# A change to a kernel

A Trainium2 kernel in raw Bass. Each change is traced through the code before it is run; then its result is given, and at the end why.

## The inputs

From the reference program:

~~~python
D_MODEL = 1024
BATCH = 1
SEQ = 256
DEPTH = 1
MIX_W = D_MODEL
HEAD_DIM = 64
ATTN_W = MIX_W // 2
N_ATTN_HEADS = ATTN_W // HEAD_DIM
N_KV_HEADS = 2
KV_W = N_KV_HEADS * HEAD_DIM
WINDOW = 128
BLOCK = 128
RET_W = MIX_W - ATTN_W
N_RET_HEADS = 4
RET_HEAD_DIM = RET_W // N_RET_HEADS
RET_CHUNK = 128
IN_W = ATTN_W + 2 * KV_W + 4 * RET_W
D_FF = 2816
CONV_WIDTH = 3
RMS_EPS = 1e-6
GN_EPS = 1e-6
MASK_VALUE = -1e30
CHUNK = 64
N_HEADS_A = 4
HEAD_DIM_A = 64
WIDTH_A = N_HEADS_A * 2 * HEAD_DIM_A
Q_BLOCK = 128
N_HEADS_B = 8
HEAD_DIM_B = 64
WIDTH_B = N_HEADS_B * HEAD_DIM_B
N_PREV_CHUNKS = 8
REL_CLIP = 128
IN_COLS = 3 * WIDTH_A + 3 * WIDTH_B + 2 * D_MODEL
N_EXPERTS = 32
TOP_K = 4
D_FF_2 = 1024
SWIGLU_ALPHA = 1.702
SWIGLU_LIMIT = 7.0
EXPERT_BLOCK = 128
DEEPNORM_ALPHA = (2 * DEPTH) ** 0.25
DEEPNORM_BETA = (8 * DEPTH) ** -0.25
LN_EPS = 1e-5
_drawn_inputs = setup_inputs
def setup_inputs(seed=0):
    out = dict(first_inputs(seed))
    for name, value in second_inputs(seed + 1).items():
        if name != "x":
            out[name + "_2"] = value
    return out
def setup_inputs(seed=0):
    import zlib
    import numpy as np
    out = dict(_drawn_inputs(seed))
    spreads = {}
    factors = {'mix_post_norm': 2.766,
     'ffn_pre_norm': 2.836,
     'conv_b': 5.997,
     'ffn_post_norm': 4.146,
     'b_gate_2': 8.0,
     'lambda_q1_2': 8.0,
     'lambda_k1_2': 8.0,
     'lambda_q2_2': 64.0,
     'lambda_k2_2': 52.688,
     'subln_w_2': 7.486,
     'rel_bias_2': 8.0,
     'w_branch_b_2': 2.949,
     'ln1_b_2': 2.677,
     'b_router_2': 19.418,
     'b_exp_in_2': 26.366,
     'b_exp_out_2': 8.0,
     'ln2_b_2': 2.85}
    for name, (base, spread) in spreads.items():
        noise = np.random.default_rng([zlib.crc32(name.encode()), seed]).standard_normal(out[name].shape)
        drawn = base * np.exp(spread * noise) if base else spread * noise
        out[name] = __import__('jax').numpy.asarray(drawn.astype(out[name].dtype))
    for name, factor in factors.items():
        out[name] = (out[name] * factor).astype(out[name].dtype)
    return out
~~~

## The kernel

This version passes the check below. Parts that the changes do not touch are left out, as marked.

~~~python
from contextlib import ExitStack
import numpy as np
import concourse.bass as bass
from concourse import mybir
F32 = mybir.dt.float32
BF16 = mybir.dt.bfloat16
I32 = mybir.dt.int32
U32 = mybir.dt.uint32
F32R = mybir.dt.float32r
ALU = mybir.AluOpType
ACT = mybir.ActivationFunctionType
AX = mybir.AxisListType
P = 128
D = 1024
SEQ = 256
T = SEQ // P
KD = D // P
HEAD = 64
RET_HEADS, RET_DIM = 4, 128
F_UP = 2816
NF = F_UP // P
E = 32
FE = 1024
XS = 32
# ... lines 25 to 27 left out
SLOTS = TRIO * XS
PASSES = -(-SEQ // SLOTS)
TURNS = E + -(-SEQ * 4 // SLOTS) + 1
EARLY = 5
GROUPS = (((0, XS),), ((0, 2 * XS),), ((0, 2 * XS), (2 * XS, XS)))
HALF = 512
KEYS = P + 2 * P
NEG = -1e30
RMS_EPS, GN_EPS, LN_EPS = 1e-6, 1e-6, 1e-5
ALPHA = 2.0 ** 0.25
LAM_INIT = 0.8 - 0.6
ALIBI_HEADS, BAND_HEADS = 4, 8
# ... lines 40 to 48 left out
def tables():
# ... lines 50 to 82 left out
    alibi = np.zeros((P, ALIBI_HEADS, KEYS), np.float32)
    for h in range(ALIBI_HEADS):
        slope = 2.0 ** (-8.0 * (h + 1) / ALIBI_HEADS)
        for t, (a, n) in enumerate(((0, P), (P, SEQ))):
            q, k = np.arange(P)[:, None] + P * t, np.arange(n)[None, :]
# ... lines 88 to 98 stand in the diff
mixed_ps post_ready
hi0 hi1 hi2 hi3 lo0 lo1 lo2 lo3 step0 step1 step2 step3 hT_lo y0_hi y1_hi y0_lo y1_lo m2_hi m2_lo m2_step oD_ready
# ... lines 101 to 107 left out
def program(nc, ins, out):
    x_dram = ins["x"].rearrange("b (t p) d -> p (b t) d", p=P)
    out_dram = out.rearrange("b (t p) d -> p (b t) d", p=P)
    with ExitStack() as ctx:
# ... lines 112 to 118 left out
        def splits(*places):
            with ExitStack() as early:
                return [early.enter_context(nc.sbuf_tensor(name, [P, *shape], dt)) for name, dt, *shape in places]
# ... lines 122 to 126 left out
        big_mem = ctx.enter_context(nc.sbuf_tensor("big_mem", [P, KD * 2 * FE + KD * D], F32))
        late = ctx.enter_context(nc.sbuf_tensor("late", [P, T * D], F32))
        x = ctx.enter_context(nc.sbuf_tensor("x", [P, T, D], F32))
        def sb(name, *shape, dt=F32):
            return ctx.enter_context(nc.sbuf_tensor(name, [P, *shape], dt))
# ... lines 132 to 158 left out
        m2 = carve(big_mem, attn + [
            ("qaT", (4, SEQ)), ("kaT", (4, SEQ)), ("va", (T, HALF)), ("qbT", (4, SEQ)), ("kbT", (4, SEQ)), ("vb", (T, HALF)),
            ("gateT", (16, SEQ)), ("oD", (T, HALF)), ("oaT", (4, SEQ)), ("obT", (4, SEQ)),
            ("junk", (T, P)), ("alibi", (ALIBI_HEADS, KEYS)), ("toep", (BAND_HEADS, SEQ))])
# ... lines 163 to 174 left out
        hT = sb("hT", KD, SEQ)
        mergedT = late[:].rearrange("p (k n) -> p k n", k=KD)
        h1 = h
        last_h = late[:].rearrange("p (t d) -> p t d", t=T)
        bias_parts = moe["bias"].bitcast(BF16).rearrange("p (n z) -> p n z", z=2)[:, 0:2 * FE, 1]
        own = moe["own"].bitcast(BF16)
        aT_all = x[:].rearrange("p t d -> p (t d)")
        back_all = hT[:].rearrange("p k n -> p (k n)").rearrange("p (b n) -> p b n", n=SEQ)
        bc = sb("bc", 4, D)
# ... lines 184 to 187 left out
        lamv = sb("lamv", 4, HEAD)
        subw = sb("subw", P)
# ... lines 190 to 196 stand in the diff
        lg = sb("lg", T, E)
        lg_const = sb("lg_const", 2, E)
# ... lines 199 to 210 left out
        further = sb("further", 2, E + 1, dt=I32)
        key = sb("key", E)
# ... lines 213 to 218 stand in the diff
        tri = stay[:, TRI:TRI + P]
        ones = stay[:, ONES:ONES + P]
        ps = ctx.enter_context(nc.psum_tensor("ps", [P, 8, 512], F32))
        block = ctx.enter_context(nc.Block())
        def both(banks):
            return ps[:, banks:banks + 2, :].rearrange("p a b -> p (a b)")
# ... lines 225 to 233 stand in the diff
            bank, at = (4 + k // 4, k % 4) if t == 0 else ((6, 7, 0, 1)[k // 2], k % 2)
# ... lines 235 to 255 left out
        def _(sp):
            def load(n, src):
                if n >= 3:
                    sp.wait_ge(s[used[n - 3][0]], used[n - 3][1])
# ... lines 260 to 266 stand in the diff
            sp.dma_start(stage[88:96, 1, :], ins["ln1_g_2"][0].rearrange("(f p) -> f p", p=P)).then_inc(s["cols_in"], 16)
            sp.dma_start(stage[96:104, 1, :], ins["ln1_b_2"][0].rearrange("(f p) -> f p", p=P)).then_inc(s["cols_in"], 16)
# ... lines 269 to 298 left out
            for c in range(6):
                if 9 + c == UP + 3:
                    sp.wait_ge(s["lo2"], NF // 2)
                load(9 + c, w_rows("w_down", 4 * c, min(4, NF - 4 * c)))
# ... lines 303 to 309 stand in the diff
            load(26, w_rows("w_branch_b_2", 0, 4))
# ... lines 311 to 337 left out
            with sp.Fori(2, E) as e:
# ... lines 339 to 349 stand in the diff
                pool.wait_ge(s["hi3"], j + 1)
                nc.gpsimd.tensor_tensor(quarter(w_lo, 3), up_slot[1][:, :, 1, :], quarter(w_hi, 3).bitcast(F32), ALU.subtract).then_inc(s["lo3"], 1)
            pool.wait_ge(s["m2_lo"], 2)
            for p in range(2, 40):
                pool.wait_ge(s["m2_hi"], p + 1)
                nc.gpsimd.tensor_tensor(split_piece(w2_lo, p), piece(p), split_piece(w2_hi, p).bitcast(F32), ALU.subtract).then_inc(s["m2_lo"], 1)
            pool.wait_ge(s["branch_ps"], KD)
            nc.gpsimd.memset(moe["bias"], 0.0).then_inc(s["bias_zeroed"], 1)
            nc.gpsimd.memset(moe["gateT"], 0.0).then_inc(s["gateT_zeroed"], 1)
        @block.tensor
# ... lines 360 to 377 stand in the diff
                        last.then_inc(s["tile_ps"], 1)
# ... lines 379 to 508 left out
            def mixed(n, t, lo, hi):
                for k in range(lo, hi):
                    last = mm(ps[:, 2 * t + n, :], m1["catT"][:, k, P * t:P * (t + 1)], cols8[(6 + n) % 3][:, k, :],
                              start=(k == 0), stop=(k == KD - 1))
                return last
# ... lines 514 to 522 left out
            last.then_inc(s["proj_ps"], 1)
            landed(pe, 7)
            for t in range(T):
# ... lines 526 to 535 stand in the diff
# ... lines 536 to 538 left out
            with pe.Fori(0, NF // 2) as j:
                for u in range(2):
                    pe.wait_ge(s[f"conv{u}"], j + 1)
                    for g in range(2):
                        b = 2 * u + g
                        pe.wait_ge(s[f"lo{b}"], j + 1)
                        for k in range(KD):
                            if u == 0 and g == 0 and k % 4 == 0:
                                pe.wait_ge(s["hT_lo"], 3 * KD // 2 + k)
# ... lines 548 to 557 stand in the diff
                    mm(out_t, y_hi[:, k, tok], w_lo[:, b, col], start=False, stop=False)
                    last = mm(out_t, y_lo[:, k, tok], w_hi[:, b, col], start=False, stop=(k == NF - 1))
                return last
            for u in range(2):
                pe.wait_ge(s[f"y{u}_lo"], NF // 2)
            for k in range(NF - 4):
                pe.wait_ge(s[f"lo{k % 4}"], NF // 2 + k // 4 + 1)
                down(k, 0)
# ... lines 566 to 583 stand in the diff
                    last.then_inc(s["toep_ps"], 1)
            pe.wait_ge(s["const_ready"], 1)
# ... lines 586 to 707 left out
            def gather(lo, hi, bank=7):
                for k in range(lo, hi):
                    c = SLOTS * (k % EARLY)
                    for t in range(T):
                        last = mm(ps[:, bank, c:c + SLOTS], h1[:, t, SEQ * (k // 2) + k % 2:SEQ * (k // 2 + 1):2], moe["picks"][:, t, :], start=(t == 0), stop=(t == T - 1))
                if hi in (EARLY, KD):
                    last.then_inc(s["gather_ps"], 1)
# ... lines 715 to 784 left out
            pe.sem_inc(s["combined"], 1)
# ... lines 786 to 791 left out
            base_reg, turn_reg = pe.alloc_register("pe_base"), pe.alloc_register("pe_turn")
            pe.reg_mov(base_reg, 0)
            pe.reg_mov(turn_reg, 0)
            def one_pass(blocks, landed_all, load_next):
# ... lines 796 to 812 left out
# ... lines 813 to 823 stand in the diff
            pe.reg_mov(extra_reg, pe.value_load(further[0:1, 0, 0:1], min_val=0, max_val=TRIO - 1))
            pe.reg_mov(more_reg, pe.value_load(further[0:1, 1, 0:1], min_val=0, max_val=PASSES - 1))
# ... lines 826 to 856 left out
        def _(act):
            run = nc.scalar.activation
            act.dma_start(stage[BGATE:BGATE + 16, 0, :], ins["b_gate_2"][0].rearrange("(f p) -> f p", p=P)).then_inc(s["cols_in"], 16)
            act.dma_start(stage[0:44, 1, :], cw[88:132]).then_inc(s["cols_in"], 16)
# ... lines 861 to 886 stand in the diff
                    if k % each == each - 1:
                        last.then_inc(s["tile_hi"], 1)
            def tile_high2(t):
                for q in range(2):
                    act.wait_ge(s["tile_ps"], 6 + 2 * t + q + 1)
                    run(hT2_hi[:, 4 * q:4 * q + 4, P * t:P * (t + 1)], ps[:, 4 + 2 * t + q, :].rearrange("p (k n) -> p k n", k=4),
                        ACT.Copy).then_inc(s["tile_hi"], 1)
# ... lines 894 to 911 left out
            def values(u):
                b = 4 + 2 * (u % 2)
                act.wait_ge(s["pv_ps"], u + 1)
                if u < 4:
                    run(m1["catT"][:, u, :], ps[:, b, 0:SEQ], ACT.Copy).then_inc(s["pv_out"], 1)
                elif u < 8:
                    head = m2["oD"][:, :, P * (u - 4):P * (u - 3)]
# ... lines 919 to 925 stand in the diff
                if lo <= j - 2 < hi:
# ... lines 927 to 929 left out
                if lo <= j < hi and with_exps:
# ... lines 931 to 938 stand in the diff
            copied(2, two(m1["qT"], 2), ps[:, 1, :])
            act.wait_ge(s["rows_ready"], 1)
            act.dma_start(rows_dram, rows[0:BAND_HEADS, :]).then_inc(s["rows_out"], 16)
# ... lines 942 to 951 left out
            for t in range(T):
                act.wait_ge(s["proj_ps"], 10 + t)
                run(m1["gate"][:, t, :], ps[:, t, :], ACT.Silu).then_inc(s["proj_act"], 1)
            attend(4, 0, 4)
            copied(12, m1["qrT"].rearrange("p a b -> p (a b)"), both(2))
# ... lines 957 to 963 stand in the diff
                u, g = b // 2, b % 2
                act.wait_ge(s[f"up{u}_in"], 32 * j + 32)
                if not isinstance(j, int):
                    act.wait_ge(s[f"step{b}"], j)
                run(quarter(w_hi, b), up_slot[u][:, :, g, :], ACT.Copy).then_inc(s[f"hi{b}"], 1)
# ... lines 969 to 982 stand in the diff
                act.wait_ge(s[f"y{u}"], j + 1)
                for g in range(2):
                    f = 2 * j + u + NF * g
                    last = run(ff["conv"][:, u, g, :], ps[:, 4 + u, SEQ * g:SEQ * (g + 1)], ACT.Identity,
                               bias=cols[:, bass.ds(CBIAS + f, 1)], scale=cols[:, bass.ds(TAP2 + f, 1)])
# ... lines 988 to 1021 left out
            def high(p):
                if p >= 40:
                    return
                if p % 4 == 0:
                    landed(act, 15 + p // 4)
                if p > W2:
                    act.wait_ge(s["m2_step"], p - W2 + 1)
                run(split_piece(w2_hi, p), piece(p), ACT.Copy).then_inc(s["m2_hi"], 1)
            def toep_half(i):
                act.wait_ge(s["toep_ps"], i + 1)
# ... lines 1032 to 1051 stand in the diff
                p = 4 * (n - 15)
# ... lines 1053 to 1088 left out
            for g in range(4):
# ... lines 1090 to 1096 stand in the diff
            for i in range(2):
                for g in range(2):
                    c = KD * g + 4 * i
                    v = m2["gateT"][:, c:c + 4, :].rearrange("p a b -> p (a b)")
                    run(v, v, ACT.Sigmoid).then_inc(s["gates_ready"], 1)
            nc.scalar.preload_act_table(ACT.Sqrt)
            def raw_hT(t, half):
# ... lines 1104 to 1114 stand in the diff
            nc.scalar.preload_act_table(ACT.Exp)
# ... lines 1116 to 1121 left out
            def part(name, at, m):
# ... lines 1123 to 1136 left out
            base_reg, turn_reg = act.alloc_register("act_base"), act.alloc_register("act_turn")
# ... lines 1138 to 1159 left out
            with act.Fori(0, E) as e:
# ... lines 1161 to 1174 left out
                    act.nop()
# ... lines 1176 to 1187 stand in the diff
                dve.wait_ge(chain, links[0])
            def dve_hT(scale):
                for k in (2, 3, 6, 7):
# ... lines 1191 to 1198 stand in the diff
                                           hT_hi[:, k, tok].bitcast(F32), ALU.mult, ALU.subtract).then_inc(s["hT_lo"], 1)
            def tile_low2(t):
                for q in range(2):
                    dve.wait_ge(s["tile_hi"], 6 + 2 * t + q + 1)
# ... lines 1203 to 1244 stand in the diff
                us = usum[:, u, :].rearrange("p (i m t) -> p i m t", i=4, m=2)
                dve.wait_ge(s["scores_ps"], u + 1)
                raw = ps[:, b:b + 2, 0:KEYS]
                if u < 8:
                    bias = m1["tab"][:, MASK1:MASK1 + KEYS] if u < 4 else m2["alibi"][:, u - 4, :]
# ... lines 1250 to 1267 left out
                halves = ((0, P), (P, KEYS))
# ... lines 1269 to 1273 left out
                else:
                    for t, (a, z) in enumerate(halves):
# ... lines 1276 to 1284 stand in the diff
                        last = v.scalar_tensor_tensor(v_head, v_head, r[:, 2 * hd + t:2 * hd + t + 1], subw[:], ALU.mult, ALU.mult)
                last.then_inc(s["oD_ready"], 1)
# ... lines 1287 to 1294 stand in the diff
            dve_hT(PRE1)
            dve.wait_ge(s["proj_ps"], 3)
            v.tensor_copy(m1["kva"], both(2)[:, 0:3 * SEQ]).then_inc(s["kva_ready"], 1)
# ... lines 1298 to 1320 left out
            for r in range(2):
                b = 4 + 2 * r
                dve.wait_ge(s["inner_ps"], r + 1)
# ... lines 1324 to 1330 stand in the diff
                for i in range(4):
                    last = v.bn_stats(bn[:, 6 * i:6 * i + 6], ps[:, b, P * i:P * (i + 1)])
# ... lines 1333 to 1343 stand in the diff
                                           mv[:, 2 * i:2 * i + 1], mv[:, 2 * i + 1:2 * i + 2], ALU.subtract, ALU.mult)
# ... lines 1345 to 1357 left out
            for a in range(2):
                last = v.tensor_reduce(lg_const[:, a, :], weighted[:, a].rearrange("p k e -> p e k"), AX.X, ALU.add)
# ... lines 1360 to 1374 stand in the diff
                dve.sem_inc(s[f"y{u}"], 1)
# ... lines 1376 to 1396 left out
            def y_low(j, u):
                place = lambda parts: parts[:, bass.ds(2 * j + u, 1), :].rearrange("p a b -> p (a b)")
# ... lines 1399 to 1416 left out
            def low(p):
# ... lines 1418 to 1429 stand in the diff
                link(v.tensor_tensor(lamv[:, 2 * i, :], lamv[:, 2 * i, :], lamv[:, 2 * i + 1, :], ALU.mult))
# ... lines 1431 to 1451 left out
            for n in range(3):
                r = slice(E, 2 * E) if n == 0 else slice(2 * E, 3 * E)
                if n == 2:
# ... lines 1455 to 1465 stand in the diff
            link(v.tensor_tensor(lg_const[:, 1, :], lg_const[:, 1, :], brow[:], ALU.add))
# ... lines 1467 to 1596 left out
            with dve.Fori(0, E) as e:
# ... lines 1598 to 1622 left out
# ... lines 1623 to 1629 stand in the diff
        "ln1_b_2", "w_router_2", "b_router_2", "w_exp_in_2", "b_exp_in_2", "w_exp_out_2", "b_exp_out_2", "ln2_g_2", "ln2_b_2"]
def kernel(**inputs):
# ... lines 1632 to 1634 left out
    arrays, ins = {}, {}
    given = {n: np.ascontiguousarray(inputs[n]) for n in _INS}
    for name, a in list(given.items()) + list(tables().items()):
        arrays["in_" + name] = a
        ins[name] = nc.dram_tensor("in_" + name, a.shape, F32, kind="ExternalInput").ap()
# ... lines 1640 to 1643 left out
~~~

## The check

Each version is built for the chip and then run in the instruction-level simulator with its race detector on. The run must end, and the outputs must be finite and agree with the reference within bounds. A version can fail by a data race, a semaphore race, a deadlock, NaN or inf, wrong values, a read of memory that it has not written, or a refusal by the build. The simulator fills memory that was never written with NaN and refuses most reads of bytes that still belong to an earlier tile.

## Change 1, to the kernel above

~~~diff
--- before.py
+++ after.py
@@ -88,11 +88,11 @@
             alibi[:, h, a:a + n] = np.where(k // 64 <= q // 64, -slope * np.abs(q - k), NEG)
     return {"tab_stay": stay, "tab_mix1": t1, "tab_alibi": alibi}
 EVENTS = """
-x_in tab_stay_in tab1_in cols_in small_in router_in tab2_in rows_in rows_out toep_in toep_ps toep_ready ln12_in bias_in
+x0_in x1_in tab_stay_in tab1_in cols_in small_in router_in tab2_in rows_in rows_out toep_in toep_ps toep_ready ln12_in bias_in
 slot0_in slot1_in slot2_in up0_in up1_in
 own_act own_dve square_ready root_ready
 sq_done h_ready cols_ps cols_ready hT_ps hT_act hT_dve
-h_tile tile_ps tile_hi ffn_ps
+h_tile h_tile_act inv_ready mean_ready eps_ready act_chain tile_ps tile_hi ffn_ps
 proj_ps proj_act kva_ready
 scores_ps biased exps_done probs_ready turn_ps turn_ev pv_ps pv_out
 rot_ready inner_ps decay_ready ret_ps ret_ready
@@ -190,7 +190,8 @@
         brow = sb("brow", E)
         router = sb("router", KD, E)
         rows = sb("rows", ROW)
-        stat = sb("stat", 64)
+        stat = sb("stat", 80)
+        eps = sb("eps", 2)
         bn = sb("bn", 32)
         usum = sb("usum", 12, 16)
         lam = sb("lam", 8)
@@ -213,6 +214,7 @@
         rank = sb("rank", E)
         turns = sb("turns", E + 1)
         order = sb("order", E + 1, dt=I32)
+        MIX_SQ, POST_SQ, FFN_SQ, CENTRED, TOTAL, MEAN = 40, 44, 48, 52, 53, 54
         rows_dram = nc.dram_tensor("rows_dram", (BAND_HEADS, ROW), F32).ap()
         ident = stay[:, IDENT:IDENT + P]
         aeye = stay[:, AEYE:AEYE + P]
@@ -225,9 +227,9 @@
         UP = 8
         def uses(n):
             return len([i for i in range(n % 3, n + 1, 3) if i != UP])
-        used = dict(enumerate([("proj_ps", c) for c in (2, 3, 5, 7, 9, 11)] + [("slot_used", 1), ("mixed_ps", 2), ("lo3", NF // 2)]
+        used = dict(enumerate([("proj_ps", c) for c in (2, 3, 5, 7, 9, 11)] + [("mixed_ps", 3), ("mixed_ps", 4), ("lo3", NF // 2)]
                               + [("lo3", NF // 2 + c) for c in range(1, 6)] + [("lo1", NF // 2 + 6)]
-                              + [("m2_lo", 4 * c) for c in range(1, 11)] + [("branch_ps", KD)] * 2 + [("slot_used", 2)]))
+                              + [("m2_lo", 4 * c) for c in range(1, 11)] + [("branch_ps", KD)] * 2 + [("slot_used", 1)]))
         first_piece = {w2_hi.name: early_piece[:, 0, :], w2_lo.name: early_piece[:, 1, :]}
         PER_BANK = (4, 2)
         def place1(t, k):
@@ -260,7 +262,8 @@
                 kind = rows4 if src.shape[1] <= 4 else cols8
                 dst = kind[n % 3][:, :src.shape[1], :src.shape[2]]
                 sp.dma_start(dst, src).then_inc(s[f"slot{n % 3}_in"], 16)
-            sp.dma_start(x[:], x_dram).then_inc(s["x_in"], 16)
+            for t in range(T):
+                sp.dma_start(x[:, t, :], x_dram[:, t, :]).then_inc(s[f"x{t}_in"], 16)
             sp.dma_start(stage[0:88, 0, :], cw[0:88]).then_inc(s["cols_in"], 16)
             sp.dma_start(stage[PRE1:PRE1 + 8, 0, :], ins["mix_pre_norm"][0].rearrange("(f p) -> f p", p=P)).then_inc(s["cols_in"], 16)
             sp.dma_start(stage[PRE2:PRE2 + 8, 0, :], ins["ffn_pre_norm"][0].rearrange("(f p) -> f p", p=P)).then_inc(s["cols_in"], 16)
@@ -303,7 +306,7 @@
             for c in range(10):
                 load(15 + c, w_cols("w_in_2", HALF * c, HALF))
                 if c == 2:
-                    sp.wait_ge(s["h_tile"], 2 * T)
+                    sp.wait_ge(s["h_tile"], 3 * T)
                     for i, name in enumerate(("ln1_g_2", "ln1_b_2", "ln2_g_2", "ln2_b_2")):
                         sp.dma_start(bc[:, i, :], ins[name].partition_broadcast(P).rearrange("p a d -> p (a d)")).then_inc(s["ln12_in"], 16)
             load(25, w_rows("w_branch_a_2", 0, 4))
@@ -339,11 +342,14 @@
                 before = sp.value_load(order[0:1, bass.ds(e - 1, 1)], min_val=0, max_val=E - 1)
                 expert(bass.ds(before, 1), sp.value_load(order[0:1, bass.ds(e, 1)], min_val=0, max_val=E - 1))
             for t in range(T):
-                sp.wait_ge(s["final_ready"], t + 1)
-                sp.dma_start(out_dram[:, t, :], last_h[:, t, :]).then_inc(s["out_done"], 16)
-            sp.wait_ge(s["out_done"], 16 * T)
+                for a in range(2):
+                    sp.wait_ge(s["final_ready"], 2 * t + a + 1)
+                    sp.dma_start(out_dram[:, t, HALF * a:HALF * (a + 1)], last_h[:, t, HALF * a:HALF * (a + 1)]).then_inc(s["out_done"], 16)
+            sp.wait_ge(s["out_done"], 16 * 2 * T)
         @block.gpsimd
         def _(pool):
+            nc.gpsimd.memset(eps[:, 0:1], RMS_EPS)
+            nc.gpsimd.memset(eps[:, 1:2], LN_EPS).then_inc(s["eps_ready"], 1)
             pool.wait_ge(s["rows_in"], 16)
             nc.gpsimd.tensor_copy(rows[0:BAND_HEADS, 0:PAD], rows[0:BAND_HEADS, PAD:PAD + 1].broadcast_to([BAND_HEADS, PAD])).then_inc(s["rows_ready"], 1)
             with pool.Fori(0, NF // 2) as j:
@@ -360,18 +366,23 @@
         def _(pe):
             mm = nc.tensor.matmul
             def to_hT():
-                pe.wait_ge(s["h_ready"], 1)
-                for k in range(KD):
-                    for t in range(T):
+                for t in range(T):
+                    pe.wait_ge(s["h_ready"], t + 1)
+                    for k in range(KD):
                         last = nc.tensor.transpose(ps[:, k // 2, 256 * (k % 2) + P * t:256 * (k % 2) + P * (t + 1)],
                                                    h[:, t, P * k:P * (k + 1)], ident)
-                    if k % 2:
-                        last.then_inc(s["hT_ps"], 1)
+                        if k % 2 and t == T - 1:
+                            last.then_inc(s["hT_ps"], 1)
                 pe.wait_ge(s["hT_act"], 4)
                 pe.wait_ge(s["hT_dve"], 4)
             def turn_tile(n, t):
-                pe.wait_ge(s["h_tile"], T * n + t + 1)
                 for k in range(KD):
+                    if n == 0 and k == 0:
+                        pe.wait_ge(s["h_tile"], t + 1)
+                    if n == 0 and k == KD // 2:
+                        pe.wait_ge(s["h_tile_act"], t + 1)
+                    if n == 1 and k % 4 == 0:
+                        pe.wait_ge(s["h_tile"], T + 2 * t + k // 4 + 1)
                     place = place1(t, k) if n == 0 else ps[:, 4 + 2 * t + k // 4, P * (k % 4):P * (k % 4 + 1)]
                     last = nc.tensor.transpose(place, h[:, t, P * k:P * (k + 1)], ident)
                     if k % 4 == 3 or (n == 0 and k % PER_BANK[t] == PER_BANK[t] - 1):
@@ -526,10 +537,8 @@
                 mixed(1, t, 0, 4)
             pe.wait_ge(s["proj_act"], 13)
             for t in range(T):
-                last = mixed(0, t, 4, KD)
-                if t == T - 1:
-                    last.then_inc(s["slot_used"], 1)
-                mixed(1, t, 4, KD).then_inc(s["mixed_ps"], 1)
+                for n in range(2):
+                    mixed(n, t, 4, KD).then_inc(s["mixed_ps"], 1)
             for t in range(T):
                 turn_tile(0, t)
             def three(out, hi, lo, x_hi, x_lo, start, stop):
@@ -548,10 +557,10 @@
                             last = three(ps[:, 4 + u, SEQ * g:SEQ * (g + 1)], quarter(w_hi, b)[:, k, :], quarter(w_lo, b)[:, k, :],
                                          hT_hi[:, k, :], hT_lo[:, k, :], k == 0, k == KD - 1)
                         last.then_inc(s[f"step{b}"], 1)
-            def down(k, t):
+            def down(k, t, halves=range(2)):
                 b = k % 4
                 tok = slice(P * t, P * (t + 1))
-                for n in range(2):
+                for n in halves:
                     col = slice(HALF * n, HALF * (n + 1))
                     out_t = ps[:, 2 * t + n, :]
                     mm(out_t, y_hi[:, k, tok], w_hi[:, b, col], start=(k == 0), stop=False)
@@ -566,18 +575,18 @@
                 down(k, 1).then_inc(s[f"step{k % 4}"], 1)
             for u in range(2):
                 pe.wait_ge(s[f"y{u}_lo"], NF // 2 + 1)
-            for k in range(NF - 4, NF):
-                pe.wait_ge(s[f"lo{k % 4}"], NF // 2 + k // 4 + 1)
-                last = down(k, 0)
-            last.then_inc(s["ffn_ps"], 1)
-            for k in range(NF - 4, NF):
-                last = down(k, 1)
-            last.then_inc(s["ffn_ps"], 1)
+            for t in range(T):
+                for n in range(2):
+                    for k in range(NF - 4, NF):
+                        if t == 0 and n == 0:
+                            pe.wait_ge(s[f"lo{k % 4}"], NF // 2 + k // 4 + 1)
+                        last = down(k, t, [n])
+                    last.then_inc(s["ffn_ps"], 1)
             pe.wait_ge(s["fold_ready"], 1)
             mm(ps[:, 7, 0:2 * E], ones, lg_const[:].rearrange("p a e -> p (a e)"), start=True, stop=True).then_inc(s["fold_ps"], 1)
             turn_tile(1, 0)
             pe.wait_ge(s["toep_in"], 16)
-            pe.wait_ge(s["post_ready"], 2 * T)
+            pe.wait_ge(s["post_ready"], 3 * T)
             for i in range(4):
                 last = mm(ps[:, i, :], stay[:, FLIP:FLIP + P], toep_flipped[:, 2 * i:2 * i + 2, :], start=True, stop=True)
                 if i % 2:
@@ -813,11 +822,10 @@
                 gather(EARLY, EARLY + 1)
                 pe.wait_ge(s["aT_ready"], base + len(blocks))
                 second(blocks, landed_all)
-                gather(EARLY + 1, EARLY + 2)
+                gather(EARLY + 1, KD)
                 for b, (at, m) in enumerate(blocks):
                     pe.wait_ge(s["y_ready"], base + b + 1)
                     combine(b, at, m, base + b)
-                gather(EARLY + 2, KD)
                 pe.reg_add(base_reg, base_reg, len(blocks))
                 pe.reg_add(turn_reg, turn_reg, 1)
             extra_reg, more_reg, next_extra, next_more = (pe.alloc_register("pe_" + z) for z in ("extra", "more", "next_extra", "next_more"))
@@ -861,26 +869,33 @@
             act.dma_start(stage[44:88, 1, :], ins["conv_b"][0].rearrange("(f p) -> f p", p=P)).then_inc(s["cols_in"], 16)
             act.dma_start(stay[:], ins["tab_stay"]).then_inc(s["tab_stay_in"], 16)
             nc.scalar.preload_act_table(ACT.Sqrt)
-            roots = [0]
-            def root(place):
-                roots[0] += 1
-                act.wait_ge(s["square_ready"], roots[0])
-                run(place, place, ACT.Sqrt).then_inc(s["root_ready"], 1)
-            def norm_roots():
-                for t in range(T):
-                    root(bn[:, 16 * t + 13:16 * t + 14])
-            def squares(src, n):
-                for t in range(T):
-                    last = run(h[:, t, :], src(t), ACT.Square, accum_out=stat[:, 2 * n + t:2 * n + t + 1])
-                    last.then_inc(s["sq_done"], 1)
-                root(stat[:, 2 * n:2 * n + 2])
+            links, squares, given = [0], [0], [0]
+            def own(ins_):
+                links[0] += 1
+                ins_.then_inc(s["act_chain"], 1)
+                act.wait_ge(s["act_chain"], links[0])
+            def square(src, junk, col, mean=None):
+                squares[0] += 1
+                bias = 0.0 if mean is None else stat[:, mean:mean + 1]
+                run(junk, src, ACT.Square, bias=bias, accum_out=stat[:, col:col + 1]).then_inc(s["sq_done"], 1)
+                act.wait_ge(s["sq_done"], squares[0])
+            def root(place, n, eps_col):
+                run(place, place, ACT.Sqrt, scale=1.0 / n, bias=eps[:, eps_col:eps_col + 1]).then_inc(s["root_ready"], 1)
+            def root_of_two(a):
+                run(stat[:, a + 1:a + 2], stat[:, a + 1:a + 2], ACT.Sqrt, scale=1.0 / D, bias=stat[:, a:a + 1]).then_inc(s["root_ready"], 1)
+            def with_eps(a):
+                own(run(stat[:, a:a + 1], stat[:, a:a + 1], ACT.Identity, scale=1.0 / D, bias=eps[:, 0:1]))
+            def root_given(place, eps_col):
+                given[0] += 1
+                act.wait_ge(s["square_ready"], given[0])
+                root(place, 1, eps_col)
             def act_hT(scale):
                 for k in (0, 1, 4, 5):
                     act.wait_ge(s["hT_ps"], k // 2 + 1)
                     run(hT[:, k, :], ps[:, k // 2, SEQ * (k % 2):SEQ * (k % 2 + 1)], ACT.Copy, scale=cols[:, scale + k:scale + k + 1]).then_inc(s["hT_act"], 1)
-            def tile_high(t):
+            def tile_high(t, part=range(KD)):
                 each = PER_BANK[t]
-                for k in range(KD):
+                for k in part:
                     if k % each == 0:
                         act.wait_ge(s["tile_ps"], 2 * t + k // each + 1)
                     last = run(hT_hi[:, k, P * t:P * (t + 1)], place1(t, k), ACT.Copy, scale=cols[:, PRE2 + k:PRE2 + k + 1])
@@ -919,7 +934,7 @@
                     run(head, ps[:, b, 0:SEQ].rearrange("p (t d) -> p t d", t=T), ACT.Copy).then_inc(s["pv_out"], 1)
                     act.wait_ge(s["pv_out"], u + 1)
                     for t in range(T):
-                        run(m2["junk"][:, t, :], head[:, t, :], ACT.Square, accum_out=stat[:, 32 + 2 * (u - 4) + t:33 + 2 * (u - 4) + t]).then_inc(s["sq_done"], 1)
+                        square(head[:, t, :], m2["junk"][:, t, :], 32 + 2 * (u - 4) + t)
                 else:
                     run(m2["obT"][:, u - 8, :], ps[:, b, 0:SEQ], ACT.Copy).then_inc(s["pv_out"], 1)
             def attend(j, lo, hi, with_exps=True):
@@ -931,8 +946,13 @@
                     exps(j)
             def two(buf, a):
                 return buf[:, a:a + 2, :].rearrange("p a b -> p (a b)")
-            act.wait_ge(s["x_in"], 16)
-            squares(lambda t: x[:, t, :], 0)
+            act.wait_ge(s["eps_ready"], 1)
+            act.wait_ge(s["x0_in"], 16)
+            square(x[:, 0, :], h[:, 0, :], 0)
+            root(stat[:, 0:1], D, 0)
+            given[0] += 1
+            act.wait_ge(s["square_ready"], given[0])
+            root(stat[:, 1:2], D, 0)
             act.wait_ge(s["cols_ready"], 1)
             act_hT(PRE1)
             copied(1, two(m1["qT"], 0), ps[:, 0, :])
@@ -957,7 +977,7 @@
             attend(5, 0, 4)
             copied(13, m1["krT"].rearrange("p a b -> p (a b)"), both(2))
             for r in range(2):
-                root(stat[:, 17 + 8 * r:24 + 8 * r:2])
+                root_given(stat[:, 17 + 8 * r:24 + 8 * r:2], 0)
             copied(14, m1["catT"][:, 4:8, :].rearrange("p (r a) b -> p r (a b)", r=2), ps[:, 5:8:2, :])
             nc.scalar.preload_act_table(ACT.Sqrt)
             def high_up(j, b):
@@ -969,14 +989,23 @@
             for q in range(4):
                 high_up(0, q)
             for t in range(T):
-                act.wait_ge(s["mixed_ps"], t + 1)
-                run(h[:, t, :], both(2 * t), ACT.Square, accum_out=stat[:, 2 + t:3 + t]).then_inc(s["sq_done"], 1)
-                root(stat[:, 2 + t:3 + t])
+                for n in range(2):
+                    act.wait_ge(s["mixed_ps"], 2 * t + n + 1)
+                    square(ps[:, 2 * t + n, :], h[:, t, HALF * n:HALF * (n + 1)], MIX_SQ + 2 * t + n)
+                    if n == 0:
+                        with_eps(MIX_SQ + 2 * t)
+                root_of_two(MIX_SQ + 2 * t)
                 if t == 1:
-                    tile_high(0)
-                act.wait_ge(s["post_ready"], t + 1)
-                run(h[:, t, :], x[:, t, :], ACT.Square, accum_out=stat[:, 4 + t:5 + t]).then_inc(s["sq_done"], 1)
-                root(stat[:, 4 + t:5 + t])
+                    tile_high(0, range(4))
+                for n in range(2):
+                    act.wait_ge(s["post_ready"], 2 * t + n + 1)
+                    square(x[:, t, HALF * n:HALF * (n + 1)], h[:, t, HALF * n:HALF * (n + 1)], POST_SQ + 2 * t + n)
+                    if n == 0:
+                        with_eps(POST_SQ + 2 * t)
+                root_of_two(POST_SQ + 2 * t)
+                act.wait_ge(s["inv_ready"], t + 1)
+                run(h[:, t, HALF:D], x[:, t, HALF:D], ACT.Copy, scale=stat[:, POST_SQ + 2 * t + 1:POST_SQ + 2 * t + 2]).then_inc(s["h_tile_act"], 1)
+            tile_high(0, range(4, KD))
             tile_high(1)
             def affine(j, u):
                 act.wait_ge(s[f"step{2 * u + 1}"], j + 1)
@@ -1032,20 +1061,29 @@
                 run(m2["toep"][:, 4 * i:4 * i + 4, :].rearrange("p h k -> p (h k)"), both(2 * i), ACT.Copy).then_inc(s["toep_ready"], 1)
             high(0)
             nc.scalar.preload_act_table(ACT.Sqrt)
-            for t in range(T):
-                act.wait_ge(s["ffn_ps"], t + 1)
-                run(h[:, t, :], both(2 * t), ACT.Square, accum_out=stat[:, 6 + t:7 + t]).then_inc(s["sq_done"], 1)
-                root(stat[:, 6 + t:7 + t])
-                if t == 1:
-                    act.wait_ge(s["fold_ps"], 1)
-                    run(lg_const[:].rearrange("p a e -> p (a e)"), ps[:, 7, 0:2 * E], ACT.Copy).then_inc(s["const_ready"], 1)
-                    act.dma_start(m2["alibi"], ins["tab_alibi"]).then_inc(s["tab2_in"], 16)
-                    act.wait_ge(s["post_ready"], 2 * T)
-                    tile_high2(0)
-                root(bn[:, 16 * t + 13:16 * t + 14])
+            def ffn_square(t, n):
+                act.wait_ge(s["ffn_ps"], 2 * t + n + 1)
+                square(ps[:, 2 * t + n, :], h[:, t, HALF * n:HALF * (n + 1)], FFN_SQ + 2 * t + n)
+                if n == 0:
+                    with_eps(FFN_SQ + 2 * t)
+                else:
+                    root_of_two(FFN_SQ + 2 * t)
+            ffn_square(0, 0)
+            ffn_square(0, 1)
+            ffn_square(1, 0)
+            act.wait_ge(s["mean_ready"], 1)
+            square(h[:, 0, :], hT[:, 0:4, :].rearrange("p a b -> p (a b)"), CENTRED, MEAN)
+            root(stat[:, CENTRED:CENTRED + 1], D, 1)
+            ffn_square(1, 1)
+            act.wait_ge(s["fold_ps"], 1)
+            run(lg_const[:].rearrange("p a e -> p (a e)"), ps[:, 7, 0:2 * E], ACT.Copy).then_inc(s["const_ready"], 1)
+            act.dma_start(m2["alibi"], ins["tab_alibi"]).then_inc(s["tab2_in"], 16)
+            high(1)
+            act.wait_ge(s["post_ready"], 3 * T + 1)
+            tile_high2(0)
+            root_given(bn[:, 29:30], 1)
             toep_half(0)
             tile_high2(1)
-            high(1)
             toep_half(1)
             high(2)
             def chunk(n, copy):
@@ -1090,7 +1128,7 @@
                 chunk(21 + g, gates(g))
                 attend(9 + g, 4, 12, False)
                 if g == 1:
-                    root(stat[:, 32:40])
+                    root(stat[:, 32:40], P, 1)
             copied(15, m2["oaT"].rearrange("p a b -> p (a b)"), both(0))
             attend(13, 4, 12)
             act.wait_ge(s["proj_act"], 33)
@@ -1104,11 +1142,11 @@
                 act.wait_ge(s["hT_ps"], 4 + 2 * t + half + 1)
                 run(hT[:, 4 * half:4 * half + 4, P * t:P * (t + 1)], ps[:, 4 + 2 * t + half, :].rearrange("p (k n) -> p k n", k=4),
                     ACT.Copy).then_inc(s["hT_act"], 1)
-            root(bn[:, 13:14])
+            root_given(bn[:, 13:14], 1)
             raw_hT(0, 0)
             raw_hT(0, 1)
             raw_hT(1, 0)
-            root(bn[:, 29:30])
+            root_given(bn[:, 29:30], 1)
             raw_hT(1, 1)
             act.wait_ge(s["part_ps"], 1)
             run(moe["part"], ps[:, 4, 0:SEQ], ACT.Copy).then_inc(s["part_ready"], 1)
@@ -1176,12 +1214,20 @@
                 act.nop()
                 act.wait_ge(s["order_ready"], 1)
                 act.reg_mov(cur_reg, act.value_load(order[0:1, bass.ds(e + 1, 1)], min_val=0, max_val=E))
-            norm_roots()
+            nc.scalar.preload_act_table(ACT.Sqrt)
+            every = act.snap(base_reg, min_val=1, max_val=2 * TURNS)
+            act.wait_ge(s["combined"], 2 * every + 1)
+            spent = hT[:].rearrange("p k n -> p (k n)")
+            own(run(spent[:, 0:D], both(2), ACT.Copy, accum_out=stat[:, TOTAL:TOTAL + 1]))
+            own(run(stat[:, MEAN:MEAN + 1], stat[:, TOTAL:TOTAL + 1], ACT.Copy, scale=-1.0 / D))
+            root_given(bn[:, 13:14], 1)
+            square(both(2), spent[:, D:2 * D], CENTRED, MEAN)
+            root(stat[:, CENTRED:CENTRED + 1], D, 1)
         @block.vector
         def _(dve):
             v = nc.vector
             chain = ctx.enter_context(nc.semaphore("dve_chain"))
-            links, powers = [0], [0]
+            links, powers, taken = [0], [0], [0]
             def link(ins_):
                 links[0] += 1
                 ins_.then_inc(chain, 1)
@@ -1191,8 +1237,8 @@
                     dve.wait_ge(s["hT_ps"], k // 2 + 1)
                     src = ps[:, k // 2, SEQ * (k % 2):SEQ * (k % 2 + 1)]
                     v.tensor_scalar(hT[:, k, :], src, cols[:, scale + k:scale + k + 1], None, ALU.mult).then_inc(s["hT_dve"], 1)
-            def tile_low(t):
-                for k in range(KD):
+            def tile_low(t, part=range(KD)):
+                for k in part:
                     dve.wait_ge(s["tile_hi"], 2 * t + k // PER_BANK[t] + 1)
                     tok = slice(P * t, P * (t + 1))
                     v.scalar_tensor_tensor(hT_lo[:, k, tok], place1(t, k), cols[:, PRE2 + k:PRE2 + k + 1],
@@ -1203,42 +1249,29 @@
                     four = (slice(4 * q, 4 * q + 4), slice(P * t, P * (t + 1)))
                     v.tensor_tensor(hT_lo[:, four[0], four[1]], ps[:, 4 + 2 * t + q, :].rearrange("p (k n) -> p k n", k=4),
                                     hT2_hi[:, four[0], four[1]].bitcast(F32), ALU.subtract).then_inc(s["hT_lo"], 1)
-            def power(dst, src, scale, eps):
+            def inverted(place):
                 powers[0] += 1
-                v.tensor_scalar(dst, src, scale, eps, ALU.mult, ALU.add).then_inc(s["square_ready"], 1)
                 dve.wait_ge(s["root_ready"], powers[0])
-                link(v.reciprocal(dst, dst))
-            def rms_h(n, sq):
+                link(v.reciprocal(place, place))
+            def given(ins_):
+                taken[0] += 1
+                ins_.then_inc(s["square_ready"], 1)
+                dve.wait_ge(s["square_ready"], taken[0])
+            def gained(sq, t, n, vec):
                 dve.wait_ge(s["sq_done"], sq)
-                r = stat[:, 2 * n:2 * n + 2]
-                power(r, r, 1.0 / D, RMS_EPS)
-                for t in range(T):
-                    last = v.tensor_scalar(h[:, t, :], x[:, t, :], stat[:, 2 * n + t:2 * n + t + 1], None, ALU.mult)
-                last.then_inc(s["h_ready"], 1)
-            def squared(place, scale, eps):
-                powers[0] += 1
-                v.tensor_scalar(place, place, scale, eps, ALU.mult, ALU.add).then_inc(s["square_ready"], 1)
-                return powers[0]
-            def inverted(place, n):
-                dve.wait_ge(s["root_ready"], n)
-                link(v.reciprocal(place, place))
-            def normed(n, t, vec):
-                r = stat[:, n + t:n + t + 1]
-                inverted(r, squared(r, 1.0 / D, RMS_EPS))
-                link(v.scalar_tensor_tensor(h[:, t, :], both(2 * t), r, bc[:, vec, :], ALU.mult, ALU.mult))
-            def layer_norm(dst, src, g, b, ready, before, between=lambda t: None):
-                for t in range(T):
-                    before(t)
-                    mv, st = bn[:, 16 * t + 12:16 * t + 14], bn[:, 16 * t:16 * t + 12].rearrange("p (a c) -> p a c", a=2)
-                    for a in range(2):
-                        last = v.bn_stats(st[:, a, :], src(t)[:, HALF * a:HALF * (a + 1)])
-                    link(last)
-                    link(v.bn_aggr(mv, bn[:, 16 * t:16 * t + 12]))
-                    taken = squared(mv[:, 1:2], 1.0, LN_EPS)
-                    between(t)
-                    inverted(mv[:, 1:2], taken)
-                    link(v.scalar_tensor_tensor(dst[:, t, :], src(t), mv[:, 0:1], bc[:, g, :], ALU.subtract, ALU.mult))
-                    v.scalar_tensor_tensor(dst[:, t, :], dst[:, t, :], mv[:, 1:2], bc[:, b, :], ALU.mult, ALU.add).then_inc(ready, 1)
+                cut = slice(HALF * n, HALF * (n + 1))
+                return v.tensor_tensor(h[:, t, cut], ps[:, 2 * t + n, :], bc[:, vec, cut], ALU.mult)
+            def moments(src, t):
+                mv, st = bn[:, 16 * t + 12:16 * t + 14], bn[:, 16 * t:16 * t + 12].rearrange("p (a c) -> p a c", a=2)
+                for a in range(2):
+                    last = v.bn_stats(st[:, a, :], src[:, HALF * a:HALF * (a + 1)])
+                link(last)
+                given(v.bn_aggr(mv, bn[:, 16 * t:16 * t + 12]))
+                return mv[:, 0:1], mv[:, 1:2]
+            def scaled(dst, src, r, b, ready):
+                for a in range(2):
+                    cut = slice(HALF * a, HALF * (a + 1))
+                    v.scalar_tensor_tensor(dst[:, cut], src[:, cut], r, bc[:, b, cut], ALU.mult, ALU.add).then_inc(ready, 1)
             def softmax(u):
                 b = 4 + 2 * (u % 2)
                 sc = m1["score"][:, u % 2, :].rearrange("p (m c) -> p m c", m=2)
@@ -1276,9 +1309,8 @@
                         last = v.tensor_tensor(sc[:, :, a:z], sc[:, :, a:z], us[:, 3, :, t:t + 1].broadcast_to([P, 2, z - a]), ALU.mult)
                 last.then_inc(s["probs_ready"], 1)
             def diff_out():
-                dve.wait_ge(s["sq_done"], 8 + 8)
                 r = stat[:, 32:32 + 2 * ALIBI_HEADS]
-                power(r, r, 1.0 / P, LN_EPS)
+                inverted(r)
                 for hd in range(ALIBI_HEADS):
                     for t in range(T):
                         v_head = m2["oD"][:, t, P * hd:P * (hd + 1)]
@@ -1287,8 +1319,11 @@
             def attend(j, lo, hi):
                 if lo <= j < hi:
                     softmax(j)
-            dve.wait_ge(s["x_in"], 16)
-            rms_h(0, 2)
+            dve.wait_ge(s["x1_in"], 16)
+            given(v.scalar_tensor_tensor(h[:, 1, :], x[:, 1, :], 1.0, x[:, 1, :], ALU.mult, ALU.mult, accum_out=stat[:, 1:2]))
+            for t in range(T):
+                inverted(stat[:, t:t + 1])
+                v.tensor_scalar(h[:, t, :], x[:, t, :], stat[:, t:t + 1], None, ALU.mult).then_inc(s["h_ready"], 1)
             dve.wait_ge(s["cols_ps"], 1)
             v.tensor_copy(cols[:], ps[:, 4, 0:NCOL]).then_inc(s["cols_ready"], 1)
             dve.wait_ge(s["cols_ready"], 1)
@@ -1324,7 +1359,7 @@
                 dec = m1["tab"][:, DECAY:DECAY + RET_HEADS * KEYS].rearrange("p (h c) -> p h c", h=RET_HEADS)
                 v.tensor_tensor(m1["inner"][:, 2 * r:2 * r + 2, :], ps[:, b:b + 2, 0:KEYS], dec[:, 2 * r:2 * r + 2, :], ALU.mult).then_inc(s["decay_ready"], 1)
             dve.wait_ge(s["proj_act"], 10)
-            mvs, taken = [stat[:, 16 + 8 * r:24 + 8 * r] for r in range(2)], []
+            mvs = [stat[:, 16 + 8 * r:24 + 8 * r] for r in range(2)]
             for r in range(2):
                 b = 4 + 2 * r
                 dve.wait_ge(s["ret_ps"], r + 1)
@@ -1333,11 +1368,10 @@
                 link(last)
                 for i in range(4):
                     last = v.bn_aggr(mvs[r][:, 2 * i:2 * i + 2], bn[:, 6 * i:6 * i + 6])
-                link(last)
-                taken.append(squared(mvs[r][:, 1:8:2], 1.0, GN_EPS))
+                given(last)
             for r in range(2):
                 b, mv = 4 + 2 * r, mvs[r]
-                inverted(mv[:, 1:8:2], taken[r])
+                inverted(mv[:, 1:8:2])
                 for i in range(4):
                     t, m = i // 2, i % 2
                     last = v.tensor_scalar(m1["ret"][:, t, P * (2 * r + m):P * (2 * r + m + 1)], ps[:, b, P * i:P * (i + 1)],
@@ -1360,15 +1394,22 @@
             link(last)
             v.tensor_copy(router[:], weighted[:, 0]).then_inc(s["fold_ready"], 1)
             for t in range(T):
-                dve.wait_ge(s["sq_done"], 3 + 2 * t)
-                normed(2, t, 0)
-                v.tensor_tensor(x[:, t, :], x[:, t, :], h[:, t, :], ALU.add).then_inc(s["post_ready"], 1)
+                gained(2 + 4 * t, t, 0, 0)
+                link(gained(3 + 4 * t, t, 1, 0))
+                r = MIX_SQ + 2 * t + 1
+                inverted(stat[:, r:r + 1])
+                for n in range(2):
+                    cut = slice(HALF * n, HALF * (n + 1))
+                    v.scalar_tensor_tensor(x[:, t, cut], h[:, t, cut], stat[:, r:r + 1], x[:, t, cut], ALU.mult, ALU.add).then_inc(s["post_ready"], 1)
                 if t == 1:
-                    tile_low(0)
-                dve.wait_ge(s["sq_done"], 4 + 2 * t)
-                r = stat[:, 4 + t:5 + t]
-                power(r, r, 1.0 / D, RMS_EPS)
-                v.tensor_scalar(h[:, t, :], x[:, t, :], r, None, ALU.mult).then_inc(s["h_tile"], 1)
+                    tile_low(0, range(4))
+                r = POST_SQ + 2 * t + 1
+                powers[0] += 1
+                dve.wait_ge(s["root_ready"], powers[0])
+                v.reciprocal(stat[:, r:r + 1], stat[:, r:r + 1]).then_inc(s["inv_ready"], 1)
+                dve.wait_ge(s["inv_ready"], t + 1)
+                v.tensor_scalar(h[:, t, 0:HALF], x[:, t, 0:HALF], stat[:, r:r + 1], None, ALU.mult).then_inc(s["h_tile"], 1)
+            tile_low(0, range(4, KD))
             tile_low(1)
             for u in range(2):
                 dve.sem_inc(s[f"conv{u}"], 1)
@@ -1418,12 +1459,31 @@
                 dve.wait_ge(s["m2_hi"], p + 1)
                 v.tensor_tensor(split_piece(w2_lo, p), piece(p), split_piece(w2_hi, p).bitcast(F32), ALU.subtract).then_inc(s["m2_lo"], 1)
             low(0)
-            def ffn_in(t):
-                dve.wait_ge(s["sq_done"], 7 + t)
-                normed(6, t, 1)
-                v.tensor_tensor(h[:, t, :], x[:, t, :], h[:, t, :], ALU.add).then_inc(s["post_ready"], 1)
-                dve.wait_ge(s["post_ready"], T + t + 1)
-            layer_norm(h, lambda t: h[:, t, :], 2, 3, s["h_tile"], ffn_in, lambda t: tile_low2(0) if t else None)
+            gained(10, 0, 0, 1)
+            gained(11, 0, 1, 1).then_inc(s["post_ready"], 1)
+            dve.wait_ge(s["post_ready"], 2 * T + 1)
+            r = stat[:, FFN_SQ + 1:FFN_SQ + 2]
+            inverted(r)
+            link(v.scalar_tensor_tensor(h[:, 0, :], h[:, 0, :], r, x[:, 0, :], ALU.mult, ALU.add, accum_out=stat[:, TOTAL:TOTAL + 1]))
+            v.tensor_scalar(stat[:, MEAN:MEAN + 1], stat[:, TOTAL:TOTAL + 1], -1.0 / D, None, ALU.mult).then_inc(s["mean_ready"], 1)
+            dve.wait_ge(s["mean_ready"], 1)
+            centred = hT[:, 4:KD, :].rearrange("p a b -> p (a b)")
+            v.scalar_tensor_tensor(centred, h[:, 0, :], stat[:, MEAN:MEAN + 1], bc[:, 2, :], ALU.add, ALU.mult)
+            gained(12, 1, 0, 1)
+            r = stat[:, CENTRED:CENTRED + 1]
+            inverted(r)
+            scaled(h[:, 0, :], centred, r, 3, s["h_tile"])
+            gained(14, 1, 1, 1).then_inc(s["post_ready"], 1)
+            dve.wait_ge(s["post_ready"], 2 * T + 2)
+            r = stat[:, FFN_SQ + 3:FFN_SQ + 4]
+            inverted(r)
+            v.scalar_tensor_tensor(h[:, 1, :], h[:, 1, :], r, x[:, 1, :], ALU.mult, ALU.add).then_inc(s["post_ready"], 1)
+            dve.wait_ge(s["post_ready"], 3 * T + 1)
+            mean, r = moments(h[:, 1, :], 1)
+            link(v.scalar_tensor_tensor(h[:, 1, :], h[:, 1, :], mean, bc[:, 2, :], ALU.subtract, ALU.mult))
+            inverted(r)
+            scaled(h[:, 1, :], h[:, 1, :], r, 3, s["h_tile"])
+            tile_low2(0)
             tile_low2(1)
             low(1)
             for i in range(2):
@@ -1455,11 +1515,14 @@
                     dve.wait_ge(s["bias_split"], 2)
                 rest = moe["bias"][r, 0:2 * FE]
                 v.tensor_tensor(rest, rest, bias_parts[r, :], ALU.subtract).then_inc(s["bias_split"], 1)
-            def mixed_in(t):
+            for t in range(T):
                 dve.wait_ge(s["out_ps"], t + 1)
                 v.scalar_tensor_tensor(x[:, t, :], h[:, t, :], ALPHA, both(2 * t), ALU.mult, ALU.add).then_inc(s["x_tile"], 1)
                 dve.wait_ge(s["x_tile"], t + 1)
-            layer_norm(h1, lambda t: x[:, t, :], 0, 1, s["h1_ready"], mixed_in)
+                mean, r = moments(x[:, t, :], t)
+                link(v.scalar_tensor_tensor(h1[:, t, :], x[:, t, :], mean, bc[:, 0, :], ALU.subtract, ALU.mult))
+                inverted(r)
+                v.scalar_tensor_tensor(h1[:, t, :], h1[:, t, :], r, bc[:, 1, :], ALU.mult, ALU.add).then_inc(s["h1_ready"], 1)
             dve.wait_ge(s["const_ready"], 1)
             shift = ssum[:, 6:8]
             link(v.tensor_tensor(shift, bn[:, 12:32:16], bn[:, 13:32:16], ALU.mult))
@@ -1623,7 +1686,14 @@
                 dve.nop()
                 dve.reg_mov(cur_reg, following_e)
             every = dve.snap(base_reg, min_val=1, max_val=2 * TURNS)
-            layer_norm(last_h, lambda t: both(2 * t), 2, 3, s["final_ready"], lambda t: dve.wait_ge(s["combined"], 2 * every + 1))
+            dve.wait_ge(s["combined"], 2 * every + 1)
+            mean, r = moments(both(0), 0)
+            link(v.scalar_tensor_tensor(last_h[:, 0, :], both(0), mean, bc[:, 2, :], ALU.subtract, ALU.mult))
+            inverted(r)
+            scaled(last_h[:, 0, :], last_h[:, 0, :], r, 3, s["final_ready"])
+            inverted(stat[:, CENTRED:CENTRED + 1])
+            link(v.scalar_tensor_tensor(last_h[:, 1, :], both(2), stat[:, MEAN:MEAN + 1], bc[:, 2, :], ALU.add, ALU.mult))
+            scaled(last_h[:, 1, :], last_h[:, 1, :], stat[:, CENTRED:CENTRED + 1], 3, s["final_ready"])
 _INS = ["x", "mix_pre_norm", "w_in", "attn_sinks", "w_out", "mix_post_norm", "ffn_pre_norm", "w_up", "conv_w", "conv_b",
         "w_down", "ffn_post_norm", "ln_in_g_2", "ln_in_b_2", "w_in_2", "b_gate_2", "lambda_q1_2", "lambda_k1_2",
         "lambda_q2_2", "lambda_k2_2", "subln_w_2", "rel_bias_2", "w_branch_a_2", "w_branch_b_2", "w_out_2", "ln1_g_2",
~~~

### Trace

1. Hunks in order.
 - EVENTS: `x_in` splits into `x0_in x1_in`; new `h_tile_act inv_ready mean_ready eps_ready act_chain`.
 - Storage: `stat` 64 to 80 columns, new `eps` (2), column names 40 to 54.
 - `used[6]`, `used[7]` become `mixed_ps` 3 and 4; the last entry becomes `slot_used` 1.
 - SP: x by halves; bc reload waits `h_tile` 3T; output in four DMAs.
 - Pool: two memsets of `eps`.
 - PE: `to_hT` t-outer; `turn_tile` waits per half; `mixed` and the last `down` per bank; `post_ready` 3T; gather 6..7 before `combine`.
 - ACT: `own/square/root/with_eps/root_of_two/root_given`, split `tile_high`, half-row squares, FFN order, junk in hT, final statistics.
 - DVE: `inverted/given/gained/moments/scaled` replace `power/squared/normed/layer_norm`.

2. `eps`: Pool increments `eps_ready` on the second memset. A Q7 core runs its own share of both in order, and the count needs all eight cores, so 1 covers both columns. ACT is the only printed reader and waits `act.wait_ge(s["eps_ready"], 1)` first. The elements of `stat` and `eps` grow by 72 bytes per partition; the whole sum is not redone here.

3. First norm. ACT squares x0 with junk in h[0], `sq_done` 1, root 1. DVE waits `x1_in`, squares x1 into h[1], `square_ready` 1; ACT roots stat[1], root 2. Does DVE read x0 without waiting `x0_in`? `inverted(stat[:, 0:1])` waits `root_ready` 1, which follows ACT's wait on x0. The same wait orders DVE's write of h[0] after ACT's junk. The accumulator is taken as the sum of the products; the Trainium skill does not say more about this instruction's accumulator. PE waits `h_ready` 1, then 2; `hT_ps` increments only at t=1, odd k, when that bank is whole.

4. `root_ready` by hand. ACT: x0 1, x1 2, group norm 3 and 4, mix0 5, post0 6, mix1 7, post1 8, FFN0 9, centred 10, FFN1 11, bn29 12, heads 13, ln1 14 and 15, final bn13 16, centred 17. DVE consumption: 1, 2; 3, 4; 5, 6 (its hand-written `powers[0] += 1`), 7, 8; 9, 10, 11, 12; `diff_out` 13; 14, 15; 16, 17. Each number names the same column on both sides.

5. `square_ready`: DVE gives x1 1, group norm 2 and 3, h[1] 4, ln1 5 and 6, final 7. ACT's `given` takes 1; 2, 3; 4; 5, 6; 7. Equal. The removed eps additions are now on ACT, as scale 1/n with bias `eps`: in `root`, n=1 for bn variances, P for heads, D for whole rows, and for rows squared by halves in `with_eps`, ahead of `root_of_two`.

6. `sq_done`: x0 1; mix0 2, 3; post0 4, 5; mix1 6, 7; post1 8, 9; FFN 10, 11, 12; centred 13; FFN 14. DVE waits `2 + 4*t` and `3 + 4*t`, giving 2, 3, 6, 7, then 10, 11, 12, 14. All match.

7. Mixing, PE side. `mixed_ps` is t0n0 1, t0n1 2, t1n0 3, t1n1 4. Slot 0 (n=0) is last read at 3 and slot 1 at 4, exactly the new `used` entries. ACT reads bank 2t+n after 2t+n+1, while PE writes another bank; DVE's `gained` reads that bank only after ACT's square completed. No pair of engines shares a bank.

8. Mixing, values. `with_eps` makes column a into sum0/D+eps; `root_of_two` makes sqrt(sum1/D + that). `own` waits `act_chain` between. DVE multiplies by the inverse and adds x, in halves, `post_ready` 1..4. Could ACT's post square overwrite h before DVE used it? It waits `post_ready` 2t+n+1, and that increment belongs to the reader of the same half.

9. h for the FFN: DVE writes columns 0..511 after root 6 or 8, hence after ACT's junk; ACT writes 512..1023 after `inv_ready`. `turn_tile(0, t)` waits `h_tile` t+1 at k=0 and `h_tile_act` t+1 at k=4. Tile 1 uses banks 6, 7, 0, 1; banks 0 and 1 held mixed t=0, and `h_tile` 2 follows DVE's and ACT's reads of them.
 Does `tile_high(0, range(4))` block? It needs `tile_ps` 1, thus `h_tile` 1, from t=0. DVE's `tile_low(0, range(4))` needs `tile_hi` 1, which ACT raises before its t=1 post waits. No cycle.
 `hT_lo` 12 still means t=1, k=0..3.

10. Last `down`: four (t, n) groups of k=18..21, `start` false, `stop` at 21. The `lo` waits at t=0, n=0 cover all four slots. `ffn_ps` 1..4 matches `2*t+n+1`.

11. FFN tail. DVE gains halves (post 5), root 9, forms h[0] with TOTAL, then MEAN, `mean_ready`. ACT has squared 10, 11, 12 before waiting for it, so no circular wait. `centred` is hT 4:8; ACT's junk is hT 0:4, disjoint. DVE waits root 10 before rewriting h[0], after ACT's read. `scaled` raises `h_tile` 3, 4; PE's `T + 2*t + k//4 + 1` asks 3, 4, later 5, 6.
 Then post 6 and, after h[1], 7. PE's 3T=6 frees banks 0..3, since DVE had waited `sq_done` 14. ACT's 3T+1=7 follows root 11, issued earlier. `root_given` needs `square_ready` 4, raised by DVE without needing `tile_hi`. SP's bc reload at `h_tile` 6 follows the last read of bc[3].
 Whether `early_piece` shares hT is in left-out lines.

12. `high(1)` moved ahead of toep. ACT has by then waited `ffn_ps` 4, so the FFN weights are dead. Its destination's placement is left out.

13. Gather: k=6 and 7 now both precede `combine`, in bank 7 columns 96..287, h1 and `picks` unchanged. k=5 already overwrote k=0's columns before `second`, so a wait for the evacuation presumably lies in the left-out lines; `gather_ps` merely rises earlier.

14. Final. ACT waits `combined`, reads banks 2 and 3 while DVE reads 0 and 1. Root 16 uses `square_ready` 7 from DVE's `moments`, whose wait does not need ACT. DVE touches banks 2 and 3 only after root 17. -TOTAL/D is added and the variance is of the centred row: correct. `final_ready` 1..4 and `out_done` 64 match. hT's old reader is `combine`.

15. Does local `own` in ACT hide `own = moe["own"]...`? Within ACT every mention is now the function. No printed ACT line indexes it; the rest is left out. The old helpers' printed callers are all replaced.

16. Nothing printed fails: counts, banks and halves agree. The riskiest new access is DVE's `centred` and ACT's junk in hT, with h[0] rewritten afterwards; `inverted(r)` on root 10 closes that. Residual doubt rests on aliases of hT, left-out users of renamed helpers, and the accumulator form. The forecast is a pass.

Verdict before the run: it passes the check (chance of passing: 75 in 100).

### Result

The version passed the check. It also gave the right result on a Trainium2 chip.

## Why change 1 passed

A near version failed with a semaphore race:

~~~text
SemaphoreRace: Activation (I-3201) waits for semaphore $100 x_in >= 16, which can be met by SP (I-52) (incremented it to 16) and also by SP (I-53) (incremented it to 32): on hardware the wait may pass after either.
~~~

From that version to this one:

~~~diff
--- before.py
+++ after.py
@@ -89,5 +89,5 @@
     return {"tab_stay": stay, "tab_mix1": t1, "tab_alibi": alibi}
 EVENTS = """
-x_in tab_stay_in tab1_in cols_in small_in router_in tab2_in rows_in rows_out toep_in toep_ps toep_ready ln12_in bias_in
+x0_in x1_in tab_stay_in tab1_in cols_in small_in router_in tab2_in rows_in rows_out toep_in toep_ps toep_ready ln12_in bias_in
 slot0_in slot1_in slot2_in up0_in up1_in
 own_act own_dve square_ready root_ready
@@ -264,5 +264,5 @@
                 sp.dma_start(dst, src).then_inc(s[f"slot{n % 3}_in"], 16)
             for t in range(T):
-                sp.dma_start(x[:, t, :], x_dram[:, t, :]).then_inc(s["x_in"], 16)
+                sp.dma_start(x[:, t, :], x_dram[:, t, :]).then_inc(s[f"x{t}_in"], 16)
             sp.dma_start(stage[0:88, 0, :], cw[0:88]).then_inc(s["cols_in"], 16)
             sp.dma_start(stage[PRE1:PRE1 + 8, 0, :], ins["mix_pre_norm"][0].rearrange("(f p) -> f p", p=P)).then_inc(s["cols_in"], 16)
@@ -948,5 +948,5 @@
                 return buf[:, a:a + 2, :].rearrange("p a b -> p (a b)")
             act.wait_ge(s["eps_ready"], 1)
-            act.wait_ge(s["x_in"], 16)
+            act.wait_ge(s["x0_in"], 16)
             square(x[:, 0, :], h[:, 0, :], 0)
             root(stat[:, 0:1], D, 0)
@@ -1079,6 +1079,7 @@
             run(lg_const[:].rearrange("p a e -> p (a e)"), ps[:, 7, 0:2 * E], ACT.Copy).then_inc(s["const_ready"], 1)
             act.dma_start(m2["alibi"], ins["tab_alibi"]).then_inc(s["tab2_in"], 16)
+            high(1)
+            act.wait_ge(s["post_ready"], 3 * T + 1)
             tile_high2(0)
-            high(1)
             root_given(bn[:, 29:30], 1)
             toep_half(0)
@@ -1319,5 +1320,5 @@
                 if lo <= j < hi:
                     softmax(j)
-            dve.wait_ge(s["x_in"], 16 * T)
+            dve.wait_ge(s["x1_in"], 16)
             given(v.scalar_tensor_tensor(h[:, 1, :], x[:, 1, :], 1.0, x[:, 1, :], ALU.mult, ALU.mult, accum_out=stat[:, 1:2]))
             for t in range(T):
@@ -1477,5 +1478,6 @@
             r = stat[:, FFN_SQ + 3:FFN_SQ + 4]
             inverted(r)
-            link(v.scalar_tensor_tensor(h[:, 1, :], h[:, 1, :], r, x[:, 1, :], ALU.mult, ALU.add))
+            v.scalar_tensor_tensor(h[:, 1, :], h[:, 1, :], r, x[:, 1, :], ALU.mult, ALU.add).then_inc(s["post_ready"], 1)
+            dve.wait_ge(s["post_ready"], 3 * T + 1)
             mean, r = moments(h[:, 1, :], 1)
             link(v.scalar_tensor_tensor(h[:, 1, :], h[:, 1, :], mean, bc[:, 2, :], ALU.subtract, ALU.mult))
~~~

The place that the near version broke is the load of x, now two DMAs that both may be in flight when ACT squares the first half. In the near version both ended in `.then_inc(s["x_in"], 16)` and ACT went on at `act.wait_ge(s["x_in"], 16)`. The message names the wait I-3201 on $100 and two increments that can meet it, SP's I-52 (to 16) and I-53 (to 32).

The message says that on hardware the wait may pass after either increment. The Trainium skill's DMA page gives the reason: the engines of one DMA finish independently, so the partial completions of two DMAs on one semaphore can add up to 16 before the first has landed. The page asks for one semaphore per transfer in flight. ACT could then square bytes of `x[:, 0, :]` that had not arrived.

This version increments `s[f"x{t}_in"]`, so `act.wait_ge(s["x0_in"], 16)` needs all 16 increments of the first DMA alone, and `dve.wait_ge(s["x1_in"], 16)` those of the second. DVE no longer waits for the first half directly. Its first read of it follows `inverted(stat[:, t:t + 1])` at t=0, which waits for `root_ready` 1; ACT raises that only after its `x0_in` wait and its square. The kernel before the change was safe at this place because one DMA carried all of x.

The two versions differ in one more matter. This version puts a `post_ready` increment on DVE's last write of `h[:, 1, :]` before `moments`, makes ACT wait for `3 * T + 1` before `tile_high2(0)`, and moves `high(1)` ahead of that call. The message concerns only the `x_in` wait, so the near run does not show whether those lines were needed.

The trace in hindsight. Recounted: 17 values of `root_ready`, seven of `square_ready`, `sq_done` 1 to 14 up to the FFN, `post_ready` 7 and `out_done` 64.

Step 3 decided it: it ties ACT to x0, DVE to x1, and DVE's read of x0 to `root_ready` 1. It never asked why x needs two semaphores, so the rule shown by the near run is missing.

The aliases of hT in step 11, the destination in step 12, the evacuation wait in step 13 and "hT's old reader is `combine`" in step 14 rested on left-out lines. The pass leaves no fault seen there, nor in the accumulator form of step 3.

To carry over. When one load is split into several DMAs so that a reader may start on the first part, check that each part in flight that a wait must single out has its own completion semaphore, and check by what an engine waiting only for a later part reaches the earlier one, as here through another wait.
